# A change to a kernel

A Trainium2 kernel in Tile. Each change is traced through the code before it is run; then its result is given, and at the end why.

## The inputs

From the reference program:

~~~python
D_MODEL = 1024
BATCH = 1
SEQ = 2048
DEPTH = 1
CTX_LEN = 256
GRID_W = 64
D_MIX = D_MODEL
D_CONV = D_MIX // 4
CONV_K = 31
D_SSM = D_MIX // 2
SSM_HEAD_DIM = 64
SSM_HEADS = D_SSM // SSM_HEAD_DIM
SSM_GROUPS = 2
SSM_STATE = 128
SSM_CONV_K = 4
SSM_CHUNK = 64
D_XBC = D_SSM + 2 * SSM_GROUPS * SSM_STATE
D_POOL = D_MIX - D_CONV - D_SSM
POOL_WINDOWS = (2, 4, 8, 16)
POOL_GROUP = D_POOL // len(POOL_WINDOWS)
D_FF = 2816
FFN_K = 3
IN_SPLITS = (D_CONV, 2 * D_CONV, 2 * D_CONV + D_SSM, 2 * D_CONV + D_SSM + D_XBC, 2 * D_CONV + D_SSM + D_XBC + 2 * SSM_HEADS)
IN_COLS = IN_SPLITS[-1] + D_POOL
N_MOD = 6
DEEPNORM_ALPHA = (2.0 * DEPTH) ** 0.25
DEEPNORM_BETA = (8.0 * DEPTH) ** -0.25
LN_EPS = 1e-5
RMS_EPS = 1e-5
DT_MIN = 1e-3
DT_MAX = 1e-1
kernel_name = 'hybrid_conv_ssd_pool_dit_block'
F32 = jnp.float32
~~~

The reference program's inputs, by name, type and shape:

~~~text
x: float32 [1, 2048, 1024]
c: float32 [1, 1024]
ctx: float32 [1, 256, 1024]
c_ctx: float32 [1024]
w_mod: float32 [1, 1024, 6144]
b_mod: float32 [1, 6144]
w_in: float32 [1, 1024, 2320]
conv_dw_w: float32 [1, 31, 256]
conv_dw_b: float32 [1, 256]
conv_ln_g: float32 [1, 256]
conv_ln_b: float32 [1, 256]
conv_pw_w: float32 [1, 256, 256]
conv_pw_b: float32 [1, 256]
ssm_conv_w: float32 [1, 2, 4, 1024]
ssm_conv_b: float32 [1, 2, 1024]
ssm_dt_bias: float32 [1, 2, 8]
ssm_A_log: float32 [1, 2, 8]
ssm_D: float32 [1, 2, 8]
ssm_norm_g: float32 [1, 512]
pool_w: float32 [1, 4, 64, 64]
pool_scale: float32 [1, 256]
w_out: float32 [1, 1024, 1024]
ln1_g: float32 [1, 1024]
ln1_b: float32 [1, 1024]
w_up: float32 [1, 1024, 5632]
ffn_dw_w: float32 [1, 3, 3, 2816]
ffn_dw_b: float32 [1, 2816]
w_down: float32 [1, 2816, 1024]
ln2_g: float32 [1, 1024]
ln2_b: float32 [1, 1024]
~~~

## The kernel

This version passes the check below. Parts that the changes do not touch are left out, as marked.

~~~python
from contextlib import ExitStack
import concourse.bass as bass
import concourse.tile as tile
from concourse import mybir
from concourse.masks import make_identity
F32 = mybir.dt.float32
F32R = mybir.dt.float32r
AL = mybir.AluOpType
AF = mybir.ActivationFunctionType
PSUM = bass.MemoryType.PSUM
P = 128
SEQ = 2048
CTX = 256
D = 1024
KD = D // P
DSSM = 512
DFF = 2816
NF = DFF // P
CH = 512
NCH = SEQ // CH
NSUB = CH // P
HEADS = 8
TAPS = 31
ALPHA = 2.0 ** 0.25
LN_EPS = 1e-5
RMS_EPS = 1e-5
GW = 64
SB = 2
CUT = 704
YB = 3
LAG = TAPS // 2
COLS = [
# ... lines 33 to 36 left out
COFF = {}
# ... lines 38 to 41 left out
NCOL = _o
class Kern:
    def __init__(self, tc, t, scratch):
        self.tc, self.nc, self.t, self.s = tc, tc.nc, t, scratch
    def run(self):
        tc, t = self.tc, self.t
        with ExitStack() as es:
            self.cp = es.enter_context(tc.tile_pool(name="cp", bufs=1))
            self.wp = es.enter_context(tc.tile_pool(name="wp", bufs=2))
            self.lp = es.enter_context(tc.tile_pool(name="lp", bufs=2))
            ea, eb = ExitStack(), ExitStack()
            self.banks(ea, (("mm", 3), ("cc", 1), ("si", 1), ("so", 2), ("lo", 1)))
            self.consts()
            self.cbs = ExitStack()
            e1, e2, e3, e4, e5 = (ExitStack() for _ in range(5))
            self.sp = e1.enter_context(tc.tile_pool(name="sp", bufs=2, side="right"))
            self.ssd_consts()
            self.pc = e5.enter_context(tc.tile_pool(name="pc", bufs=2, side="right"))
            self.mod_first()
            self.p1 = e4.enter_context(tc.tile_pool(name="p1", bufs=2))
            e7 = ExitStack()
            self.ph = e7.enter_context(tc.tile_pool(name="ph", bufs=12))
            self.sd = [self.p1, self.p1]
            tail, side = self.sweep1()
            e5.close()
            e7.close()
            self.p2 = e2.enter_context(self.right("p2"))
            self.ngr = self.row(self.p2, t["norm_row"], "ngr")
            cat = [None] * 8
            with self.right("ss") as self.sd[1]:
                for _ in self.merge(tail, self.bwd(NCH - 1, cat, NSUB), side):
                    pass
            e4.close()
            ea.close()
            self.banks(eb, (("mm", 3), ("cv", 2), ("si", 1), ("so", 1), ("lo", 1)))
            self.p3 = e3.enter_context(tc.tile_pool(name="p3", bufs=2, reuse_waits="tile"))
            for _ in self.mix(NCH - 1, cat):
                pass
            self.ffn_pre()
            hs = self.ffn_h2(NCH - 1)
            for c in reversed(range(1, NCH)):
                side = self.back(c - 1)
                for f, _ in enumerate(self.ffn_up(c, hs)):
                    next(side, None)
                    if c == NCH - 1 or f % 2:
                        next(side, None)
                for _ in side:
                    pass
                hs = self.ffn_h2(c - 1)
            e2.close()
            e1.close()
            self.pd = es.enter_context(tc.tile_pool(name="pd", bufs=1, side="right", reuse_waits="tile"))
            wd = []
            for f, _ in enumerate(self.ffn_up(0, hs)):
                if f % 2:
                    wd.append(self.down_w(0, f // 2))
            e3.close()
            eb.close()
            self.dn = es.enter_context(tc.tile_pool(name="dn", bufs=8, space=PSUM, reuse_waits="tile"))
            self.p4 = es.enter_context(tc.tile_pool(name="p4", bufs=2, reuse_waits="tile"))
            self.ffn_rows()
            self.ffn_down(wd)
    def right(self, name):
        return self.tc.tile_pool(name=name, bufs=2, side="right", reuse_waits="tile")
    def merge(self, *gens):
        gens = list(gens)
        while gens:
            for g in list(gens):
                if next(g, gens) is gens:
                    gens.remove(g)
            yield
    def banks(self, es, what):
        for n, b in what:
            setattr(self, n, es.enter_context(self.tc.tile_pool(name=n, bufs=b, space=PSUM, reuse_waits="tile")))
    def bank(self, pool, name):
        return pool.tile([P, 512], F32, tag="b", name=name)
    def col(self, n, i):
        return self.cols[:, COFF[n] + i : COFF[n] + i + 1]
    def split(self, src, hi, lo):
        nc = self.nc
        nc.scalar.activation(hi, src, AF.Copy)
        nc.gpsimd.tensor_tensor(lo, src, hi.bitcast(F32), AL.subtract)
    def load_w(self, src, name):
        w = self.wp.tile([P, 1024], F32, tag="wraw", name=f"wr_{name}")
        hi = self.wp.tile([P, 1024], F32R, tag="whi", name=f"wh_{name}", bufs=3)
        lo = self.wp.tile([P, 1024], F32R, tag="wlo", name=f"wl_{name}", bufs=3)
        self.nc.sync.dma_start(w.rearrange("p (k t) -> p k t", k=2) if len(src.shape) == 3 else w, src)
        self.split(w, hi, lo)
        return hi, lo
    def mm3(self, out, a, b, first, last):
        nc = self.nc
        nc.tensor.matmul(out, a[0], b[0], start=first, stop=False)
        nc.tensor.matmul(out, a[0], b[1], start=False, stop=False)
        nc.tensor.matmul(out, a[1], b[0], start=False, stop=last)
    def rstd(self, out, var, pool, n, name, scale=1.0, eps=LN_EPS, np_=P):
        nc = self.nc
        v = pool.tile([P, n], F32, tag=f"rv{n}", name=f"rv_{name}")[:np_]
        nc.vector.tensor_scalar(v, var, scale, eps, AL.mult, AL.add)
        r = pool.tile([P, n], F32, tag=f"rr{n}", name=f"rr_{name}")[:np_]
        nc.gpsimd.tensor_tensor(r, v, self.mhalf[:np_, 0:1].to_broadcast([np_, n]), AL.pow)
        q = pool.tile([P, n], F32, tag=f"rq{n}", name=f"rq_{name}")[:np_]
        nc.vector.tensor_tensor(q, r, r, AL.mult)
        nc.vector.tensor_tensor(q, q, v, AL.mult)
        nc.vector.tensor_scalar(q, q, -0.5, 1.5, AL.mult, AL.add)
        nc.vector.tensor_tensor(out, r, q, AL.mult)
    def consts(self):
        nc, cp, t = self.nc, self.cp, self.t
        self.cols = cp.tile([P, NCOL], F32, name="cols")
        nc.sync.dma_start(self.cols, t["cols"])
        self.ident = cp.tile([P, P], F32, name="ident")
        make_identity(nc, self.ident)
        self.mhalf = cp.tile([P, 1], F32, name="mhalf")
        nc.gpsimd.memset(self.mhalf, -0.5)
        self.modc = cp.tile([P, 16, 2], F32, name="modc")
        self.modc2 = cp.tile([P, 32], F32, name="modc2")
        self.h2s = cp.tile([P, 8], F32, name="h2s")
        self.h2b = cp.tile([P, 8], F32, name="h2b")
        self.s = dict(self.s)
    def ssd_consts(self):
        nc, sp, t = self.nc, self.sp, self.t
        one = dict(bufs=1)
        self.tri = sp.tile([P, 2, P], F32, name="tri", **one)
        self.ones = sp.tile([P, P], F32, name="ones", **one)
# ... lines 165 to 168 left out
        self.drow = sp.tile([P, 2, 8], F32, name="drow", **one)
        nc.sync.dma_start(self.drow, t["d_rows"].unsqueeze(0).to_broadcast([P, 2, 8]))
        self.dtb = sp.tile([P, 16], F32, name="dtb", **one)
        nc.sync.dma_start(self.dtb, t["dt_rows"][0:1, :].to_broadcast([P, 16]))
        self.Arow = sp.tile([P, 16], F32, name="Arow", **one)
# ... lines 174 to 176 left out
        self.acol = {}
        self.state = [None, None]
    def mod_first(self):
        nc, tc, cp, t = self.nc, self.tc, self.cp, self.t
        self.scol = cp.tile([P, 8, 2], F32, name="scol")
        nc.scalar.activation(self.scol.rearrange("p k m -> p (k m)"), self.cols[:, COFF["cs"] : COFF["cs"] + 16], AF.Silu)
        mc = self.modc.rearrange("p (g j) m -> p g j m", g=2)
        bm = self.cols[:, COFF["bmod"] : COFF["bmod"] + 16].rearrange("p (g j) -> p g j", g=2)
        with tc.tile_pool(name="pm", bufs=2) as pm:
            for q in range(2):
                js = slice(4 * q, 4 * q + 4)
                bank = self.bank(self.mm, f"mod{q}")
                acc = [pm.tile([P, 512], F32, tag=f"ma{m}", name=f"ma{q}_{m}", bufs=1) for m in range(2)]
                for k in range(KD):
                    w = pm.tile([P, 1024], F32, tag="wm", name=f"wm{q}_{k}", bufs=8)
                    nc.sync.dma_start(w, t["w_mod"][q, k])
                    nc.tensor.matmul(bank[0:2, :], self.scol[:, k, :], w[:, 512:1024], start=(k == 0), stop=(k == KD - 1))
                    for m in range(2):
                        sk = self.scol[:, k, m : m + 1]
                        if k == 0:
                            nc.vector.tensor_scalar(acc[m], w[:, 0:512], sk, 0.0, AL.mult, AL.add)
                        else:
                            nc.vector.scalar_tensor_tensor(acc[m], w[:, 0:512], sk, acc[m], AL.mult, AL.add)
                row = pm.tile([2, 512], F32, tag="mrow", name=f"mrow{q}")
                nc.scalar.activation(row, bank[0:2, :], AF.Copy)
                tp = self.bank(self.si, f"modT{q}")
                for j in range(4):
                    nc.tensor.transpose(tp[:, 2 * j : 2 * j + 2], row[:, j * P : (j + 1) * P], self.ident[0:2, 0:2])
                    for m in range(2):
                        o = 8 + 4 * j + 2 * m
                        nc.tensor.matmul(tp[:, o : o + 2], acc[m][:, j * P : (j + 1) * P], self.ones[:, 0:2], start=True, stop=True)
                bq = [bm[:, g, js].unsqueeze(2).to_broadcast([P, 4, 2]) for g in range(2)]
                nc.vector.tensor_tensor(mc[:, 0, js, :], tp[:, 8:24].rearrange("p (j m b) -> p j m b", m=2, b=2)[:, :, :, 0], bq[0], AL.add)
                nc.vector.scalar_tensor_tensor(mc[:, 1, js, :], tp[:, 0:8].rearrange("p (j m) -> p j m", m=2), 1.0, bq[1], AL.add, AL.add)
    def mod_half(self, q):
        nc, t, p1 = self.nc, self.t, self.p1
        acc = self.bank(self.lo, f"macp{q}")
        tot = self.p1.tile([P, 512], F32, tag="c31", name=f"macc{q}", bufs=3)
        for k in range(KD):
            w = self.p1.tile([P, 512], F32, tag="c31", name=f"wm2_{q}_{k}", bufs=3)
            nc.sync.dma_start(w, t["w_mod2"][q, k])
            sk = self.scol[:, k, 0:1]
            if k == 0:
                nc.vector.tensor_scalar(acc, w, sk, 0.0, AL.mult, AL.add)
            else:
                nc.vector.scalar_tensor_tensor(tot if k == KD - 1 else acc, w, sk, acc, AL.mult, AL.add)
        ps = self.bank(self.lo, f"modp{q}")
        for j in range(4):
            nc.tensor.matmul(ps[:, 2 * j : 2 * j + 2], tot[:, j * P : (j + 1) * P], self.ones[:, 0:2], start=True, stop=True)
        nc.vector.tensor_tensor(
            self.modc2[:, 4 * q : 4 * q + 4], ps[:, 0:8].rearrange("p (j m) -> p j m", m=2)[:, :, 0],
            self.cols[:, COFF["bmod"] + 16 + 4 * q : COFF["bmod"] + 20 + 4 * q], AL.add)
    def mod_finish(self):
        nc = self.nc
        s1 = self.modc2[:, 16:24]
        nc.vector.tensor_scalar(s1, s1, 1.0, 1.0, AL.mult, AL.add)
        g1 = self.cols[:, COFF["ln1_g"] : COFF["ln1_g"] + 8]
        b1 = self.cols[:, COFF["ln1_b"] : COFF["ln1_b"] + 8]
        nc.vector.tensor_tensor(self.h2s, s1, g1, AL.mult)
        nc.vector.tensor_tensor(self.h2b, s1, b1, AL.mult)
        nc.vector.tensor_tensor(self.h2b, self.h2b, self.modc2[:, 8:16], AL.add)
        self.g1a = self.cp.tile([P, 8], F32, name="g1a")
        nc.vector.tensor_scalar(self.g1a, self.modc2[:, 0:8], 1.0 / ALPHA, 0.0, AL.mult, AL.add)
        for r, o in ((1, 24),):
            tp = self.bank(self.mm, f"grT{r}")
            nc.tensor.transpose(tp[0:8, 0:P], self.modc2[:, o : o + 8], self.ident)
            gr = self.p1.tile([8, P], F32, tag="grow", name=f"grow{r}", bufs=1)
            nc.vector.tensor_copy(gr, tp[0:8, 0:P])
            nc.sync.dma_start(self.s[f"g{r + 1}"][0].rearrange("(a b) -> a b", b=P), gr)
    def make_h(self, src, n, m, name):
        nc, p1 = self.nc, self.p1
        hs = []
        for k in range(KD):
            x = self.pc.tile([P, 512], F32, tag="xr", name=f"x_{name}_{k}", bufs=3)
            nc.sync.dma_start(x[:, :n], src(k))
            hi = self.ph.tile([P, 512], F32R, tag="hhi", name=f"hhi_{name}_{k}", bufs=8)
            lo = self.ph.tile([P, 512], F32R, tag="hlo", name=f"hlo_{name}_{k}", bufs=8)
            nc.scalar.activation(x[:, :n], x[:, :n], AF.Identity, bias=self.modc[:, k, m : m + 1], scale=self.modc[:, 8 + k, m : m + 1])
            self.split(x[:, :n], hi[:, :n], lo[:, :n])
            hs.append((hi, lo))
        return hs
    def proj(self, w, hs, n, name, order=tuple(range(KD))):
        ps = self.bank(self.mm, f"ps_{name}")
        for k in order:
            a = [v[:, k * P : (k + 1) * P] for v in w]
            self.mm3(ps[:, :n], a, [v[:, :n] for v in hs[k]], k == order[0], k == order[-1])
        return ps
    def conv4(self, out, raw, lo, n, d, j, name):
        nc = self.nc
        acc = self.pc.tile([P, 515], F32, tag="cacc", name=f"ca_{name}", bufs=3)
        base = COFF["sc_w"] + (d * 8 + j) * 4
        for k in range(4):
            off = lo + (k if d == 0 else 3 - k)
            wk = self.cols[:, base + k : base + k + 1]
            if k == 0:
                nc.scalar.activation(acc[:, :n], raw[:, off : off + n], AF.Identity, bias=self.col("sc_b", d * 8 + j), scale=wk)
            else:
                nc.vector.scalar_tensor_tensor(acc[:, :n], raw[:, off : off + n], wk, acc[:, :n], AL.mult, AL.add)
        nc.scalar.activation(out, acc[:, :n], AF.Silu)
    def dt_path(self, hs, n, key, name):
        nc, sp = self.nc, self.sp
# ... lines 278 to 281 left out
        raw = self.p1.tile([40, 512], F32, tag="dtraw", name=f"dtr_{name}", bufs=1)
# ... lines 283 to 287 left out
        def tl(tag, cols=64, bufs=1):
            return (self.p1 if tag[2] == "_" else sp).tile([P, cols], F32, tag=tag, name=f"{tag}_{name}", bufs=bufs)
        x, e, q, s_, s2 = tl("dt_x"), tl("dt_e"), tl("dt_q"), tl("dt_s"), tl("dt_s2")
        V = nc.vector
# ... lines 292 to 312 left out
        def v4(v):
            return v.rearrange("p (d s h) -> p d s h", d=2, s=ns)
# ... lines 315 to 327 left out
        exf = sp.tile([P, 3, w], F32, tag=f"ex{key}", name=f"ex_{name}", bufs=1)
# ... lines 329 to 335 left out
        if key == "x":
            return None
        rows = self.p1.tile([32, 2, P], F32, tag="arows", name=f"ar_{name}", bufs=1)
        V.tensor_copy(rows[0:nh], cps[0:nh, 256:512].rearrange("p (d l) -> p d l", d=2))
        return rows
    def ssd_in(self, d, key, s, ui, off, want_y, name):
# ... lines 342 to 344 left out
        def hb(v):
            return v.unsqueeze(2).to_broadcast([P, 8, 64])
        def h3(v):
            return v.rearrange("p (h e) -> p h e", h=8)
        r = {}
        if want_y:
            E = self.sd[d].tile([P, 8, P], F32, tag="E", name=f"E_{name}", bufs=SB)
# ... lines 352 to 361 left out
        btm = self.sd[d].tile([P, 256], F32, tag="btm", name=f"btm_{name}", bufs=SB)
        nc.scalar.activation(btm, bps[:, 0:256], AF.Copy)
        if want_y:
            gtm = self.sd[d].tile([P, 2, P], F32, tag="gtm", name=f"gtm_{name}", bufs=2)
# ... lines 366 to 372 left out
        xde = self.sd[d].tile([P, 512], F32, tag="xde", name=f"xde_{name}", bufs=SB)
        nc.vector.tensor_tensor(h3(xde), h3(xps), hb(ex[:, 2, d, s, :]), AL.mult)
        if want_y:
            xdt = self.sd[d].tile([P, 512], F32, tag="xdt", name=f"xdt_{name}", bufs=SB)
            nc.vector.tensor_tensor(h3(xdt), h3(xps), hb(dt[:, d, s, :]), AL.mult)
            xD = self.sd[d].tile([P, 512], F32, tag="xD", name=f"xD_{name}", bufs=SB)
# ... lines 379 to 384 left out
    def ssd_out(self, d, key, s, r, name):
        nc, sp = self.nc, self.sp
        dt, cum, ex = self.acol[key]
        def hb(v):
            return v.unsqueeze(2).to_broadcast([P, 8, 64])
        def h3(v):
            return v.rearrange("p (h e) -> p h e", h=8)
# ... lines 392 to 395 left out
        new = (sp if d else self.p1).tile([P, 512], F32, tag=f"state{d}", name=f"state_{name}")
        if st is None:
            nc.vector.tensor_copy(new, sps)
        else:
# ... lines 400 to 402 left out
        if "E" not in r:
            return None
        yo = self.bank(self.so, f"yo_{name}")
        for g in range(2):
            nc.tensor.matmul(yo[:, g * 256 : (g + 1) * 256], r["C"][g], st[:, g * 256 : (g + 1) * 256], start=True, stop=True)
        y = self.sd[d].tile([P, 512], F32, tag="y", name=f"y_{name}", bufs=NSUB if d else 2)
# ... lines 409 to 415 left out
    def ctx_part(self):
        nc, t, p1 = self.nc, self.t, self.p1
        n = CTX
        hs = self.make_h(lambda k: t["ctxT"][k], n, 1, "ctx")
        uf = []
        for j in range(6):
            ps = self.proj(self.load_w(t["w_x"][j], f"cx{j}"), hs, n, f"cx{j}")
            raw = self.pc.tile([P, 518], F32, tag="raw", name=f"raw_cx{j}", bufs=3)
# ... lines 424 to 426 left out
            f = self.p1.tile([P, 512], F32, tag="uf", name=f"uf_cx{j}", bufs=8)
# ... lines 428 to 432 left out
            for d, s, o in ((0, i, i * P), (1, 1 - i, n + (1 - i) * P)):
                nm = f"c{d}_{i}"
                self.ssd_out(d, "x", s, self.ssd_in(d, "x", s, uf, o, False, nm), nm)
    def sweep1(self):
        nc, t, p1 = self.nc, self.t, self.p1
        wd = self.pc.tile([P, 512], F32, tag="xr", name="wd_raw", bufs=3)[:, 0:320].rearrange("p (k c) -> p k c", k=8)
        nc.sync.dma_start(wd, t["w_dt"])
        hi = p1.tile([P, 8, 40], F32R, name="wd_hi", bufs=1)
        lo = p1.tile([P, 8, 40], F32R, name="wd_lo", bufs=1)
        self.split(wd, hi, lo)
        self.wdt = (hi, lo)
        self.pw = self.sp.tile([P, 2, 256], F32, name="pw", bufs=1)
        nc.sync.dma_start(self.pw, t["conv_pw_w"].rearrange("(k p) c -> p k c", p=P))
        self.plw = self.sp.tile([P, 2, P], F32, name="plw", bufs=1)
        nc.sync.dma_start(self.plw, t["pool_w"])
        self.pedge = self.sp.tile([P, 2, 16], F32, name="pedge", bufs=1)
        nc.sync.dma_start(self.pedge, t["pool_edge"])
        self.ctx_part()
        self.hal = None
        zero = p1.tile([P, LAG], F32, name="zero", bufs=1)
        nc.gpsimd.memset(zero, 0.0)
        for q in range(4):
            for o in (0, LAG + SEQ):
                nc.sync.dma_start(self.s["br"][q, :, o : o + LAG], zero)
        side = self.mods()
        for c in range(NCH):
            side = self.chunk(c, side)
        return side
    def mods(self):
        for q in range(8):
            self.mod_half(q)
            yield
        self.mod_finish()
    def scan_fwd(self, c, uf):
        ins = {}
        def fwd(s):
            ins[s] = self.ssd_in(0, c, s, uf, s * P, True, f"f{c}_{s}")
        def out(s):
            y = self.ssd_out(0, c, s, ins[s], f"f{c}_{s}")
            self.nc.sync.dma_start(self.s[f"yf{c}"][s * P : (s + 1) * P, :], y)
        fwd(0)
        yield
        for s in range(NSUB):
            if s + 1 < NSUB:
                fwd(s + 1)
                yield
            out(s)
            yield
    def chunk(self, c, side):
        nc, t, p1 = self.nc, self.t, self.p1
        n = CH
        last = c == NCH - 1
        def tick():
            next(side, None)
        hs = self.make_h(lambda k: t["xT"][k, :, c * CH : (c + 1) * CH], n, 0, f"c{c}")
        rows = self.dt_path(hs, n, c, f"c{c}")
        for d in range(2):
            nc.sync.dma_start(self.s[f"arow{c}"][d].rearrange("s h l -> (s h) l"), rows[:, d, :])
        tick()
        for _ in self.glu(c, hs):
            tick()
        conv = self.branches(c if last else c - 1, p1, self.cc) if c else None
        if c:
            side = self.merge(side, conv, conv)
        for _ in self.ppool(c, hs):
            tick()
        for _ in self.zproj(c, hs):
            tick()
        if c and not last:
            for _ in side:
                pass
        hal = None if last else p1.tile([P, 8, 3], F32, tag="hal", name=f"hal{c}")
        uf = [None] * 8
        for j in (4, 5, 6, 7, 0, 1, 2, 3):
            ps = self.proj(self.load_w(t["w_x"][j], f"x{c}_{j}"), hs, n, f"x{c}_{j}")
            raw = self.pc.tile([P, 518], F32, tag="raw", name=f"raw{c}_{j}", bufs=3)
            if c == 0:
                nc.gpsimd.memset(raw[:, 0:3], 0.0)
            else:
                nc.gpsimd.tensor_copy(raw[:, 0:3], self.hal[:, j, :])
            nc.scalar.activation(raw[:, 3:515], ps, AF.Copy)
            if last:
                nc.gpsimd.memset(raw[:, 515:518], 0.0)
            else:
                nc.gpsimd.tensor_copy(hal[:, j, :], raw[:, 512:515])
            f = self.p1.tile([P, 512], F32, tag="uf", name=f"uf{c}_{j}", bufs=8)
            self.conv4(f, raw, 0, n, 0, j, f"f{c}_{j}")
            uf[j] = f
            b = self.pc.tile([P, 515], F32, tag="ubc", name=f"ub{c}_{j}", bufs=2)
            i0 = 3 if c == 0 else 0
            m = 515 - i0 if last else 512 - i0
            self.conv4(b[:, :m], raw, i0, m, 1, j, f"b{c}_{j}")
            t0 = c * CH - 3 + i0
            nc.sync.dma_start(self.s["ub"][j, :, t0 : t0 + m], b[:, :m])
            if c == 0:
                tick()
        self.hal = hal
        if c == 0:
            for _ in side:
                pass
        scan = self.scan_fwd(c, uf)
        return (scan, conv) if last else scan
    def glu(self, c, hs):
        nc, t, p1, n = self.nc, self.t, self.p1, CH
        gl = p1.tile([P, 2, CH], F32, tag="gl", name=f"gl{c}")
        for j in range(2):
            pg = self.proj(self.load_w(t["w_x"][10 + j], f"g{c}_{j}"), hs, n, f"g{c}_{j}")
            sg = p1.tile([P, 512], F32, tag="z", name=f"sg{c}_{j}")
            yield
            nc.scalar.activation(sg, pg, AF.Tanh, scale=0.5)
            nc.vector.tensor_scalar(sg, sg, 0.5, 0.5, AL.mult, AL.add)
            pv = self.proj(self.load_w(t["w_x"][8 + j], f"a{c}_{j}"), hs, n, f"a{c}_{j}")
            nc.vector.tensor_tensor(gl[:, j, :], pv, sg, AL.mult)
            nc.sync.dma_start(self.s["br"][j, :, LAG + c * CH : LAG + (c + 1) * CH], gl[:, j, :])
            yield
    def ppool(self, c, hs):
        nc, t, p1, n = self.nc, self.t, self.p1, CH
        pb = p1.tile([P, 2, CH], F32, tag="gl", name=f"pb{c}")
        for j in range(2):
            pp = self.proj(self.load_w(t["w_x"][12 + j], f"p{c}_{j}"), hs, n, f"p{c}_{j}")
            nc.scalar.activation(pb[:, j, :], pp, AF.Copy)
            nc.sync.dma_start(self.s["br"][2 + j, :, LAG + c * CH : LAG + (c + 1) * CH], pb[:, j, :])
            yield
    def zproj(self, c, hs):
        nc, t, p1, n = self.nc, self.t, self.p1, CH
        zt = []
        for j in range(4):
            pz = self.proj(self.load_w(t["w_x"][14 + j], f"z{c}_{j}"), hs, n, f"z{c}_{j}")
            z = p1.tile([P, 512], F32, tag="zt", name=f"zt{c}_{j}", bufs=4)
            nc.scalar.activation(z, pz, AF.Copy)
            zt.append(z)
            yield
        for i in range(4):
            tp = self.bank(self.lo, f"zT{c}_{i}")
            for j in range(4):
                nc.tensor.transpose(tp[:, j * P : (j + 1) * P], zt[j][:, i * P : (i + 1) * P], self.ident)
            z = p1.tile([P, 512], F32, tag="z", name=f"zs{c}_{i}", bufs=2)
            nc.scalar.activation(z, tp, AF.Silu)
            nc.sync.dma_start(self.s[f"zs{c}"][i * P : (i + 1) * P, :], z)
            yield
    def branches(self, c, cb, bank):
        nc = self.nc
        t0 = c * CH
        def win(q):
            b = cb.tile([P, 2, CH + 2 * LAG], F32, tag="win", name=f"win{c}_{q}", bufs=1)
            nc.sync.dma_start(b, self.s["br"][2 * q : 2 * q + 2, :, t0 : t0 + CH + 2 * LAG].rearrange("j p t -> p j t"))
            return b
        yield from self.conv_branch(c, cb, win(0), bank)
        b = win(1)
        for j in range(2):
            self.pool_branch(c, cb, b, j)
            yield
    def keep(self, cb, ps, c, q, **kw):
        y = cb.tile([P, 512], F32, tag="cvt", name=f"ya{c}_{q}")
        self.nc.scalar.activation(y, ps, **kw)
        self.nc.sync.dma_start(self.s[f"yac{c}"][q], y)
    def conv_branch(self, c, cb, gl, bank):
        nc = self.nc
        accs = []
        for j in range(2):
            w = [self.col("dw_w", j * TAPS + k) for k in range(TAPS)]
            out = cb.tile([P, CH], F32, tag="c31", name=f"c31_{c}_{j}", bufs=3)
            acc = self.bank(bank, f"c31p_{c}_{j}") if bank else out
            nc.scalar.activation(acc, gl[:, j, 0:CH], AF.Identity, bias=self.col("dw_b", j), scale=w[0])
            for k in range(1, TAPS):
                nc.vector.scalar_tensor_tensor(out if k == TAPS - 1 else acc, gl[:, j, k : k + CH], w[k], acc, AL.mult, AL.add)
                if k % 6 == 0:
                    yield
            accs.append(out)
        mv = self.lp.tile([P, 4, 2], F32, tag="cmv", name=f"cmv{c}")
        cv = []
        for q in (0, 2):
            tp = self.bank(self.lo, f"ct{c}_{q}")
            for s in range(2):
                for j in range(2):
                    o = s * 256 + j * P
                    nc.tensor.transpose(tp[:, o : o + P], accs[j][:, (q + s) * P : (q + s + 1) * P], self.ident)
            v = cb.tile([P, 512], F32, tag="cvt", name=f"ctv{c}_{q}")
            nc.scalar.activation(v, tp, AF.Copy)
            for s in range(2):
                x = v[:, s * 256 : (s + 1) * 256]
                cv.append(x)
                st = self.lp.tile([P, 6], F32, tag="cst", name=f"cst{c}_{q}_{s}")
                nc.vector.bn_stats(st, x)
                nc.vector.bn_aggr(mv[:, q + s, :], st)
        rs = self.lp.tile([P, 4], F32, tag="crs", name=f"crs{c}")
        self.rstd(rs, mv[:, :, 1], self.lp, 4, f"c{c}")
        for s in range(4):
            nc.vector.tensor_scalar(cv[s], cv[s], mv[:, s, 0:1], rs[:, s : s + 1], AL.subtract, AL.mult)
        yield
        for j in range(2):
            bt = self.bank(self.lo, f"cb{c}_{j}")
            for s in range(4):
                nc.tensor.transpose(bt[:, s * P : (s + 1) * P], cv[s][:, j * P : (j + 1) * P], self.ident)
            nc.scalar.activation(accs[j], bt, AF.Silu, bias=self.col("ln_b", j), scale=self.col("ln_g", j))
        yield
        for m in range(2):
            ps = self.bank(self.lo, f"pw{c}_{m}")
            for k in range(2):
                nc.tensor.matmul(ps, self.pw[:, k, m * P : (m + 1) * P], accs[k], start=(k == 0), stop=(k == 1))
            self.keep(cb, ps, c, m, func=AF.Identity, bias=self.col("pw_b", m), scale=1.0)
        yield
    def pool_branch(self, c, cb, pb, j):
        nc = self.nc
        G = nc.gpsimd
        n = CH
        b = pb[:, j, :]
        s2 = cb.tile([P, 544], F32, tag="ps2", name=f"ps2_{c}_{j}", bufs=1)
        s4 = cb.tile([P, 544], F32, tag="ps4", name=f"ps4_{c}_{j}", bufs=1)
        def dbl(dst, src, i0, m, sh, p0=0):
            G.tensor_tensor(dst[p0:, i0 : i0 + m], src[p0:, i0 : i0 + m], src[p0:, i0 + sh : i0 + sh + m], AL.add)
        if j == 0:
            dbl(s2, b, 13, n + 2, 1)
            dbl(s4, s2, 13, n, 2, 64)
            parts = [(0, s2, 14), (64, s4, 13)]
        else:
            dbl(s2, b, 7, n + 14, 1)
            dbl(s4, s2, 7, n + 12, 2)
            dbl(s2, s4, 7, n + 8, 4)
            dbl(s4, s2, 7, n, 8, 64)
            parts = [(0, s2, 11), (64, s4, 7)]
        r = cb.tile([P, CH], F32, tag="c31", name=f"pr{c}_{j}", bufs=3)
        for p0, sm, off in parts:
            pr = slice(p0, p0 + 64)
            if c == 0:
                nc.vector.tensor_tensor(sm[pr, off : off + 8], sm[pr, off : off + 8], self.pedge[pr, j, 0:8], AL.mult)
            if c == NCH - 1:
                e = off + n - 8
                nc.vector.tensor_tensor(sm[pr, e : e + 8], sm[pr, e : e + 8], self.pedge[pr, j, 8:16], AL.mult)
            nc.vector.scalar_tensor_tensor(r[pr, :], sm[pr, off : off + n], self.cols[pr, COFF["p_inv"] + j : COFF["p_inv"] + j + 1], b[pr, LAG : LAG + n], AL.mult, AL.subtract)
        ps = self.bank(self.lo, f"pl{c}_{j}")
        nc.tensor.matmul(ps, self.plw[:, j, :], r, start=True, stop=True)
        self.keep(cb, ps, c, 2 + j, func=AF.Copy, scale=self.col("p_scale", j))
    def row(self, pool, src, name):
        n = src.shape[-1]
        r = pool.tile([P, n], F32, name=name, bufs=1)
        self.nc.sync.dma_start(r, src.to_broadcast([P, n]))
        return r
    def back(self, c):
        cat = [None] * 8
        if c == NCH - 2:
            self.cb = self.cbs.enter_context(self.right("cb"))
            side = self.branches(c, self.cb, None)
        else:
            side = iter(())
        with self.right("ss") as self.sd[1]:
            yield from self.merge(self.bwd(c, cat, 0), side, side)
        self.cbs.close()
        yield from self.mix(c, cat)
    def yac(self, c, cat):
        nc = self.nc
        for j in (0, 1, 6, 7):
            yr = self.mx.tile([P, 512], F32, tag="yac", name=f"yac{c}_{j}")
            nc.sync.dma_start(yr, self.s[f"yac{c}"][j if j < 2 else j - 4])
            hi = self.mx.tile([P, 512], F32R, tag="yah", name=f"yah{c}_{j}", bufs=4)
            lo = self.mx.tile([P, 512], F32R, tag="yal", name=f"yal{c}_{j}", bufs=4)
            self.split(yr, hi, lo)
            cat[j] = (hi, lo)
    def bwd(self, c, cat, lag):
        nc, p2 = self.nc, self.p2
        ybh = p2.tile([P, 4, 512], F32R, tag="ybh", name=f"ybh{c}", bufs=1)
        ybl = p2.tile([P, 4, 512], F32R, tag="ybl", name=f"ybl{c}", bufs=1)
        for i in range(4):
            cat[2 + i] = (ybh[:, i, :], ybl[:, i, :])
        ins = {}
        def first(s):
            t0 = c * CH + s * P
            u = self.sd[1].tile([P, 8, P], F32, tag="ur", name=f"ubr{c}_{s}")
            nc.scalar.dma_start(u, self.s["ub"][:, :, t0 : t0 + P].rearrange("j p t -> p j t"))
            ins[s] = self.ssd_in(1, c, s, [u[:, j, :] for j in range(8)], 0, True, f"b{c}_{s}")
        def scan(s):
            ins[s] = self.ssd_out(1, c, s, ins[s], f"b{c}_{s}")
        def rest(s):
            nm = f"{c}_{s}"
            rs_ = slice(s * P, (s + 1) * P)
            yf = p2.tile([P, 512], F32, tag="yf", name=f"yfr{nm}", bufs=YB)
            nc.sync.dma_start(yf, self.s[f"yf{c}"][rs_, :])
            zs = p2.tile([P, 512], F32, tag="yf", name=f"zsr{nm}", bufs=YB)
            nc.sync.dma_start(zs, self.s[f"zs{c}"][rs_, :])
            nc.vector.tensor_tensor(yf, yf, ins[s], AL.add)
            nc.vector.tensor_tensor(yf, yf, zs, AL.mult)
            sq = p2.tile([P, 1], F32, tag="sq", name=f"sq{nm}")
            nc.scalar.activation(zs, yf, AF.Square, accum_out=sq)
            rs = p2.tile([P, 1], F32, tag="yrs", name=f"yrs{nm}")
            self.rstd(rs, sq, p2, 1, f"y{nm}", scale=1.0 / DSSM, eps=RMS_EPS)
            nc.vector.scalar_tensor_tensor(yf, yf, rs, self.ngr, AL.mult, AL.mult)
            tp = self.bank(self.lo, f"yt{nm}")
            for i in range(4):
                nc.tensor.transpose(tp[:, i * P : (i + 1) * P], yf[:, i * P : (i + 1) * P], self.ident)
            tp3 = tp.rearrange("p (i l) -> p i l", i=4)
            ts = slice(s * P, (s + 1) * P)
            nc.scalar.activation(ybh[:, :, ts], tp3, AF.Copy)
            nc.vector.tensor_tensor(ybl[:, :, ts], tp3, ybh[:, :, ts].bitcast(F32), AL.subtract)
        order = list(reversed(range(NSUB)))
        first(order[0])
        yield
        for n, s in enumerate(order):
            if n + 1 < NSUB:
                first(order[n + 1])
                yield
            scan(s)
            if not lag:
                rest(s)
            yield
        for s in order if lag else ():
            rest(s)
            yield
    def mix(self, c, cat):
        with self.right("mx") as self.mx:
            self.yac(c, cat)
            if c < NCH - 1:
                yield
                yield
            yield from self.mix_rows(c, cat)
    def mix_rows(self, c, cat):
        nc, t = self.nc, self.t
        cs = slice(c * CH, (c + 1) * CH)
        xs = self.mx.tile([P, 4, 1024], F32, tag="xt", name=f"xt{c}", bufs=1)
        def turn(f):
            tp = self.bank(self.lo, f"rT{c}_{f}")
            for i in range(4):
                nc.tensor.transpose(tp[:, i * P : (i + 1) * P], rt[f][:, i * P : (i + 1) * P], self.ident)
            nc.scalar.activation(xs[:, :, f * P : (f + 1) * P], tp.rearrange("p (i l) -> p i l", i=4), AF.Copy)
        rt = []
        for f in range(8):
            x = self.mx.tile([P, 512], F32, tag="rt", name=f"rt{c}_{f}", bufs=2)
            nc.sync.dma_start(x, t["xT"][f, :, cs])
            ps = self.proj(self.load_w(t["w_o"][f], f"o{c}_{f}"), cat, CH, f"o{c}_{f}", (0, 1, 6, 7, 2, 3, 4, 5))
            nc.vector.scalar_tensor_tensor(x, ps, self.g1a[:, f : f + 1], x, AL.mult, AL.add)
            rt.append(x)
            if f:
                turn(f - 1)
            yield
        turn(7)
        for i in range(4):
# ... lines 768 to 770 left out
            nc.sync.dma_start(self.s[f"x1n{c}"][i * P : (i + 1) * P, :], x)
        yield
        for f in range(8):
            tp = self.bank(self.lo, f"ht{c}_{f}")
            for i in range(4):
                nc.tensor.transpose(tp[:, i * P : (i + 1) * P], xs[:, i, f * P : (f + 1) * P], self.ident)
            h = self.lp.tile([P, 512], F32, tag="ctv", name=f"h2_{c}_{f}")
            nc.scalar.activation(h, tp, AF.Identity, bias=self.h2b[:, f : f + 1], scale=self.h2s[:, f : f + 1])
            nc.sync.dma_start(self.s[f"h2T{c}"][f], h)
            if f % 4 == 3:
                yield
    def ln_stat(self, x, pool, name, eps=LN_EPS):
        nc = self.nc
        st = pool.tile([P, 2, 6], F32, tag="lst", bufs=4, name=f"st_{name}")
        for h in range(2):
            nc.vector.bn_stats(st[:, h, :], x[:, h * 512 : (h + 1) * 512])
        mv = pool.tile([P, 2], F32, tag="lmv", bufs=4, name=f"mv_{name}")
        nc.vector.bn_aggr(mv, st)
        rs = pool.tile([P, 1], F32, tag="lrs", bufs=4, name=f"rs_{name}")
        self.rstd(rs, mv[:, 1:2], pool, 1, name, eps=eps)
        return mv, rs
    def ffn_pre(self):
        nc, p3 = self.nc, self.p3
        self.gbuf = []
        for i in range(3):
            g = p3.tile([P, 12, 66], F32, name=f"gbuf{i}", bufs=1)
            nc.gpsimd.memset(g, 0.0)
            self.gbuf.append(g)
        self.gi = 0
    def ffn_rows(self):
        nc, t, p4 = self.nc, self.t, self.p4
        self.g2r = self.row(p4, self.s["g2"], "g2r")
        self.agr = self.row(p4, t["ln_rows"][0:1, :], "agr")
        self.abr = self.row(p4, t["ln_rows"][1:2, :], "abr")
        for r in (self.agr, self.abr):
            nc.gpsimd.tensor_scalar(r, r, ALPHA, 0.0, AL.mult, AL.add)
        self.l2g = self.row(p4, t["ln_rows"][2:3, :], "l2g")
        self.l2b = self.row(p4, t["ln_rows"][3:4, :], "l2b")
    def ffn_h2(self, c):
        nc, p3 = self.nc, self.p3
        n = CH if c == NCH - 1 else CH + P
        hs = []
        for k in range(KD):
            h = p3.tile([P, CH + P], F32, tag="h2r", name=f"h2r{c}_{k}")
            nc.sync.dma_start(h[:, 0:CH], self.s[f"h2T{c}"][k])
            if n > CH:
                nc.sync.dma_start(h[:, CH:n], self.s[f"h2T{c + 1}"][k, :, 0:P])
            hi = p3.tile([P, CH + P], F32R, tag="h2h", name=f"h2h{c}_{k}", bufs=11)
            lo = p3.tile([P, CH + P], F32R, tag="h2l", name=f"h2l{c}_{k}", bufs=11)
            self.split(h[:, :n], hi[:, :n], lo[:, :n])
            hs.append((hi, lo))
        return hs
    def ffn_up(self, c, hs):
        nc, t, p3 = self.nc, self.t, self.p3
        n = CH if c == NCH - 1 else CH + P
        v0 = P if c else 0
        spans = [(v0, n - v0)] if c else [(0, n // 2), (n // 2, n // 2)]
        for f in range(NF):
            G = self.gbuf[self.gi % 3]
            self.gi += 1
            if c < NCH - 1:
                car = p3.tile([P, 3, GW], F32, tag="car", name=f"car{c}_{f}", bufs=3)
                nc.sync.dma_start(car, self.s[f"gc{c + 1}"][f])
            w = self.load_w(t["w_up"][f, 0], f"ug{c}_{f}")
            ps = self.bank(self.mm, f"ug{c}_{f}")
            for k in range(KD):
                self.mm3(ps, [v[:, k * P : (k + 1) * P] for v in w], [v[:, 0:CH] for v in hs[k]], k == 0, k == KD - 1)
            nc.scalar.activation(G[:, 1:9, 1:65], ps.rearrange("p (r w) -> p r w", w=GW), AF.Copy)
            if c < NCH - 1:
                nc.gpsimd.tensor_copy(G[:, 9:12, 1:65], car)
            if c:
                nc.sync.dma_start(self.s[f"gc{c}"][f], G[:, 1:4, 1:65])
            accf = p3.tile([P, CH + P], F32, tag="fg", name=f"fg{c}_{f}")
            wc = [self.col("f_w", f * 9 + i) for i in range(9)]
            for o, m in spans:
                r0, nr = 1 + o // GW, m // GW
                acc = self.bank(self.cv, f"fa{c}_{f}_{o}")[:, :m].rearrange("p (r w) -> p r w", w=GW)
                nc.scalar.activation(acc, G[:, r0 : r0 + nr, 1:65], AF.Identity, bias=self.col("f_b", f), scale=wc[4])
                for i in range(9):
                    if i != 4:
                        dr, dc = r0 - 1 + i // 3, i % 3
                        nc.vector.scalar_tensor_tensor(acc, G[:, dr : dr + nr, dc : dc + GW], wc[i], acc, AL.mult, AL.add)
                nc.scalar.activation(accf[:, o - v0 : o - v0 + m], acc.rearrange("p r w -> p (r w)"), AF.Gelu_apprx_tanh)
            w = self.load_w(t["w_up"][f, 1], f"uv{c}_{f}")
            g = p3.tile([P, CH + P], F32, tag="g", name=f"g{c}_{f}", bufs=3)
            for o, m in spans:
                ps = self.bank(self.mm, f"uv{c}_{f}_{o}")[:, :m]
                for k in range(KD):
                    self.mm3(ps, [v[:, k * P : (k + 1) * P] for v in w], [v[:, o : o + m] for v in hs[k]], k == 0, k == KD - 1)
                nc.vector.tensor_tensor(g[:, o - v0 : o - v0 + m], ps, accf[:, o - v0 : o - v0 + m], AL.mult)
            nc.sync.dma_start(self.s[f"gs{c}"][f, :, v0:CH], g[:, 0 : CH - v0])
            if n > CH:
                nc.sync.dma_start(self.s[f"gs{c + 1}"][f, :, 0:P], g[:, CH - v0 : n - v0])
            yield
    def down_w(self, hf, kp):
        nc = self.nc
        w = self.wp.tile([P, 1024], F32, tag="wraw", name=f"wr_d{hf}_{kp}")
        hi = self.pd.tile([P, 1024], F32R, tag="dh", name=f"dh{hf}_{kp}", bufs=NF // 2)
        lo = self.pd.tile([P, 1024], F32R, tag="dl", name=f"dl{hf}_{kp}", bufs=NF // 2)
        nc.sync.dma_start(w, self.t["w_dn"][hf, kp])
        self.split(w, hi, lo)
        return hi, lo
    def ffn_down(self, wd):
        nc, p4 = self.nc, self.p4
        part = {}
        for hf in range(2):
            hsl = slice(hf * 512, (hf + 1) * 512)
            for c in reversed(range(NCH)):
                end = hf == 1 and c == 0
                acc = [self.bank(self.dn, f"d{c}_{hf}_{i}") for i in range(4)]
                rs, late = [], []
                for kp in range(NF // 2):
                    if len(wd) <= kp:
                        wd.append(self.down_w(hf, kp))
                    g = self.load_w(self.s[f"gs{c}"][2 * kp : 2 * kp + 2].rearrange("k p t -> p k t"), f"g{c}_{hf}_{kp}")
                    for kk in range(2):
                        k = kp * 2 + kk
                        ks = slice(kk * 512, (kk + 1) * 512)
                        a, b = [v[:, ks] for v in g], [v[:, ks] for v in wd[kp]]
                        if end and k >= NF - 3:
                            late.append((k, a, b))
                            continue
                        for i in range(4):
                            self.mm3(acc[i], [v[:, i * P : (i + 1) * P] for v in a], b, k == 0, k == NF - 1)
                    if hf == 1 and kp == 4:
                        for i in range(4):
                            rs.append(self.res_row(c, i))
                if late:
                    with self.tc.manual_schedule(engines={mybir.EngineType.PE}):
                        for i in range(4):
                            for k, a, b in late:
                                self.mm3(acc[i], [v[:, i * P : (i + 1) * P] for v in a], b, False, k == NF - 1)
                for i in range(4):
                    if hf == 0:
                        m = part[c, i] = p4.tile([P, 512], F32, tag="part", name=f"fm{c}_{i}", bufs=16)
                        nc.vector.tensor_tensor(m, acc[i], self.g2r[:, hsl], AL.mult)
                    else:
                        r = rs[i]
                        nc.vector.tensor_tensor(r[:, 0:512], r[:, 0:512], part[c, i], AL.add)
                        m = p4.tile([P, 512], F32, tag="fm", name=f"fn{c}_{i}")
                        nc.vector.tensor_tensor(m, acc[i], self.g2r[:, hsl], AL.mult)
                        (nc.gpsimd if end else nc.vector).tensor_tensor(r[:, hsl], r[:, hsl], m, AL.add)
                if hf == 1:
# ... lines 914 to 916 left out
    def res_row(self, c, i):
        nc = self.nc
        r = self.p4.tile([P, 1024], F32, tag="r1", name=f"r1_{c}_{i}", bufs=4)
        nc.sync.dma_start(r, self.s[f"x1n{c}"][i * P : (i + 1) * P, :])
        nc.vector.tensor_tensor(r, r, self.agr, AL.mult)
        nc.vector.tensor_tensor(r, r, self.abr, AL.add)
        return r
    def finish_row(self, c, i, r):
# ... lines 925 to 930 left out
        else:
            nb = self.lp.tile([P, 1], F32, tag="lnb", name=f"nb{c}_{i}")
# ... lines 933 to 938 left out
SCRATCH = {
    "ub": (8, P, SEQ), "g1": (1, D), "g2": (1, D), "br": (4, P, SEQ + 2 * LAG),
}
for _c in range(NCH):
    SCRATCH.update({
        f"yf{_c}": (CH, DSSM), f"zs{_c}": (CH, DSSM), f"yac{_c}": (4, P, CH), f"h2T{_c}": (8, P, CH),
# ... lines 945 to 948 left out
    def a(n):
        return np.asarray(inp[n], dtype=np.float32) if np.asarray(inp[n]).dtype != np.float32 else np.asarray(inp[n])
    def colt(v):
        return v.reshape(-1, P).T
    def mt(w):
        return w.reshape(KD, P, -1, P).transpose(2, 1, 0, 3)
    def pairs(w):
        k = w.shape[0] // P
        return w.reshape(k // 2, 2, P, w.shape[1]).transpose(0, 2, 1, 3)
# ... lines 958 to 1017 left out
def build(arrays, debug=()):
    import concourse.bacc as bacc
    nc = bacc.Bacc("TRN2", target_bir_lowering=False, num_devices=1, dynamic_dma_scratch_size=1024)
    t = {k: nc.dram_tensor(f"in_{k}", v.shape, F32, kind="ExternalInput").ap() for k, v in arrays.items()}
    t["out"] = nc.dram_tensor("out_0", (SEQ, D), F32, kind="ExternalOutput").ap()
    with tile.TileContext(nc, schedule_with_timeline_sim=True) as tc:
        with tc.tile_pool(name="scr", bufs=1, space=bass.MemoryType.DRAM) as dp:
            s = {}
            for k, shape in SCRATCH.items():
                if k in debug:
                    s[k] = nc.dram_tensor(f"dbg_{k}", shape, F32, kind="ExternalOutput").ap()
                else:
                    s[k] = dp.tile(list(shape), F32, name=f"scr_{k}")
            Kern(tc, t, s).run()
    return nc
def kernel(**inputs):
    from concourse.bass_utils import run_bass_kernel_spmd
    arrays = layout(inputs)
    nc = build(arrays)
    r = run_bass_kernel_spmd(nc, [{f"in_{k}": v for k, v in arrays.items()}], core_ids=[0])
    return r.results[0]["out_0"].reshape(1, SEQ, D)
~~~

## The check

Each version is built for the chip and then run in the instruction-level simulator with its race detector on. The run must end, and the outputs must be finite and agree with the reference within bounds. A version can fail by a data race, a semaphore race, a deadlock, NaN or inf, wrong values, a read of memory that it has not written, or a refusal by the build. The simulator fills memory that was never written with NaN and refuses most reads of bytes that still belong to an earlier tile. Tile gives a tile its slot at its first write; tiles of one tag take their slots in the order in which the code first writes them, while other ready work may be reordered; a deadlock over slots is found when the kernel is built. The race detector takes semaphore waits and drains, with what follows from them, as order. Queue order serves between TensorE's matmuls and transposes, except in the row-tile case below; on another engine it does not order a compute instruction's write after an earlier compute instruction's read, whatever the distance. It also counts as data races, when nothing orders them, two engines on one PSUM bank and 32-partition quadrant, reads included; two matmuls from different row tiles of one tiling mode into one bank and quadrant; and two Pool instructions in which different Q7 cores both read or both write the same 16 partitions, the cores being counted from each operand's start partition. A wait on an engine's compute instruction covers its earlier compute instructions. Most reads of SBUF or PSUM bytes last written under another tensor's name are refused, padding included.

## Change 1, to the kernel above

~~~diff
--- before.py
+++ after.py
@@ -79,12 +79,17 @@
                 pass
             self.ffn_pre()
             hs = self.ffn_h2(NCH - 1)
+            cb = e2.enter_context(self.right("cb"))
+            convs = [self.branches(c, cb, None) for c in reversed(range(NCH - 1))]
             for c in reversed(range(1, NCH)):
                 side = self.back(c - 1)
                 for f, _ in enumerate(self.ffn_up(c, hs)):
                     next(side, None)
                     if c == NCH - 1 or f % 2:
                         next(side, None)
+                    for _ in range(2 if len(convs) == NCH - 1 else 1):
+                        if convs and next(convs[0], self) is self:
+                            convs.pop(0)
                 for _ in side:
                     pass
                 hs = self.ffn_h2(c - 1)
@@ -210,7 +215,7 @@
                 nc.vector.scalar_tensor_tensor(mc[:, 1, js, :], tp[:, 0:8].rearrange("p (j m) -> p j m", m=2), 1.0, bq[1], AL.add, AL.add)
     def mod_half(self, q):
         nc, t, p1 = self.nc, self.t, self.p1
-        acc = self.bank(self.lo, f"macp{q}")
+        acc = self.bank(self.cc, f"macp{q}")
         tot = self.p1.tile([P, 512], F32, tag="c31", name=f"macc{q}", bufs=3)
         for k in range(KD):
             w = self.p1.tile([P, 512], F32, tag="c31", name=f"wm2_{q}_{k}", bufs=3)
@@ -220,6 +225,9 @@
                 nc.vector.tensor_scalar(acc, w, sk, 0.0, AL.mult, AL.add)
             else:
                 nc.vector.scalar_tensor_tensor(tot if k == KD - 1 else acc, w, sk, acc, AL.mult, AL.add)
+        return tot
+    def mod_sum(self, q, tot):
+        nc = self.nc
         ps = self.bank(self.lo, f"modp{q}")
         for j in range(4):
             nc.tensor.matmul(ps[:, 2 * j : 2 * j + 2], tot[:, j * P : (j + 1) * P], self.ones[:, 0:2], start=True, stop=True)
@@ -459,9 +467,15 @@
             side = self.chunk(c, side)
         return side
     def mods(self):
+        late = None
         for q in range(8):
-            self.mod_half(q)
-            yield
+            acc = self.mod_half(q)
+            yield
+            if late:
+                self.mod_sum(*late)
+            late = (q, acc)
+        yield
+        self.mod_sum(*late)
         self.mod_finish()
     def scan_fwd(self, c, uf):
         ins = {}
@@ -491,8 +505,8 @@
         tick()
         for _ in self.glu(c, hs):
             tick()
-        conv = self.branches(c if last else c - 1, p1, self.cc) if c else None
-        if c:
+        conv = self.branches(c, p1, self.cc) if last else None
+        if last:
             side = self.merge(side, conv, conv)
         for _ in self.ppool(c, hs):
             tick()
@@ -524,8 +538,7 @@
             self.conv4(b[:, :m], raw, i0, m, 1, j, f"b{c}_{j}")
             t0 = c * CH - 3 + i0
             nc.sync.dma_start(self.s["ub"][j, :, t0 : t0 + m], b[:, :m])
-            if c == 0:
-                tick()
+            tick()
         self.hal = hal
         if c == 0:
             for _ in side:
@@ -596,9 +609,11 @@
             nc.scalar.activation(acc, gl[:, j, 0:CH], AF.Identity, bias=self.col("dw_b", j), scale=w[0])
             for k in range(1, TAPS):
                 nc.vector.scalar_tensor_tensor(out if k == TAPS - 1 else acc, gl[:, j, k : k + CH], w[k], acc, AL.mult, AL.add)
-                if k % 6 == 0:
+                if k % 4 == 0:
                     yield
             accs.append(out)
+            yield
+        yield
         mv = self.lp.tile([P, 4, 2], F32, tag="cmv", name=f"cmv{c}")
         cv = []
         for q in (0, 2):
@@ -619,6 +634,7 @@
         self.rstd(rs, mv[:, :, 1], self.lp, 4, f"c{c}")
         for s in range(4):
             nc.vector.tensor_scalar(cv[s], cv[s], mv[:, s, 0:1], rs[:, s : s + 1], AL.subtract, AL.mult)
+        yield
         yield
         for j in range(2):
             bt = self.bank(self.lo, f"cb{c}_{j}")
@@ -670,14 +686,8 @@
         return r
     def back(self, c):
         cat = [None] * 8
-        if c == NCH - 2:
-            self.cb = self.cbs.enter_context(self.right("cb"))
-            side = self.branches(c, self.cb, None)
-        else:
-            side = iter(())
         with self.right("ss") as self.sd[1]:
-            yield from self.merge(self.bwd(c, cat, 0), side, side)
-        self.cbs.close()
+            yield from self.bwd(c, cat, 0)
         yield from self.mix(c, cat)
     def yac(self, c, cat):
         nc = self.nc
~~~

### Trace

1. Hunks in order.
 - run: opens a right-side pool `cb` in e2 and makes three generators `branches(2)`, `branches(1)`, `branches(0)`. They are advanced in the ffn_up loop, 2 steps per f while all three remain, then 1.
 - mod_half: accumulator moves from bank `lo` to `cc`, and `tot` is returned. The sum part becomes `mod_sum`, on `lo`.
 - mods: `mod_sum(q)` is issued one step late, after `mod_half(q+1)`.
 - chunk: `branches` is now made only for the last chunk, and the merge happens only there.
 - chunk: `tick()` now runs in every chunk's w_x loop.
 - conv_branch: yields at k % 4, one after each j, one after the loop, and one more after the normalisation.
 - back: no `cb`, no merge with branches, no `cbs.close()`.

2. mods: can slots run out? Tag "c31" has 3 slots in p1. `tot(q)` is first written at k = 7 and is now read after `mod_half(q+1)`. At that half's k = 7, the live tiles are tot(q), w(q+1,7) and tot(q+1), which is three. The matmuls of `mod_sum(q)` need only tot(q), `ones` and a `lo` bank, none of them held by mod_half(q+1). The accumulator in `cc` (one buffer) ends its life at the k = 7 instruction that writes `tot`, so the next half can take it. Chunk 0 exhausts mods, and `branches` first uses `cc` in chunk 3. This closes.

3. mod_finish still follows the last `mod_sum`, so `modc2[:, 28:32]` is written before use. `self.ones` comes from ssd_consts, as before. Operands are unchanged in kind: VectorE writes fp32 to PSUM with one PSUM input and one SBUF input, which is legal.

4. Chunk 3: does scan(2) end before the uf slots turn over? scan_fwd has 8 yields, and ppool and zproj give 2 + 8 = 10 ticks, so it is done before the w_x loop. For conv(3), `win(0)` reads br[0:2], and glu(3) was traced before `side = self.merge(side, conv, conv)`. `win(1)` comes after all of conv_branch, when both ppool ticks are long past. Extra ticks on a finished side are harmless through `next(side, None)`. The leftover of conv(3) is drained by run's merge with bwd(3), before `mix(NCH - 1, cat)` reads yac3. This closes.

5. Space on the right side. Formerly `cb` lived beside `ss` and closed before `mx` opened; now it lives beside `mx` too. Printed ss tiles: ur 8192, E 8192, btm 2048, gtm 2048, xde 4096, xdt 4096, xD 4096, y 8192, together 40960 bytes. mx: xt 16384, rt 4096, yac 4096, yah 8192, yal 8192, together 40960. So cb + mx is no larger than the old cb + ss, from the printed tiles (ssd_in and ssd_out are partly left out). The pool stack order stays p2, cb, then ss or mx, last in first out. No shortage.

6. Who writes yac0, yac1 and yac2 now? Only `keep`, called from `branches`. The chunk hunk removed the sweep's branches(0) and branches(1), and the back hunk removed branches(2), which used to be merged with bwd and completed before `mix`. The sole remaining source is the `convs` list. Question: does conv(2) reach `keep` before `mix(2)` reads yac2?

7. Count conv(2). Per j, k = 4, 8, 12, 16, 20, 24, 28 give 7 yields, plus one after `accs.append(out)`, so 8; two j make 16. The yield after the loop is number 17. After normalisation come 18 and 19, and after the `bt` loop 20. The `pw` loop, which calls `keep(cb, ps, c, m, ...)`, runs on next 21. The pool parts write quarters 2 and 3 on nexts 22 and 23, and next 24 ends it.

8. Count back(2), driven in the loop with c = 3. `bwd(2, cat, 0)` yields once after `first(order[0])`, then 2 for each of n = 0, 1, 2 and 1 for n = 3: eight yields. On the ninth next, bwd ends, mix opens mx and `self.yac(c, cat)` runs before mix's own yields. With c == NCH - 1 there are two side nexts per f: f = 0 does 1 and 2, f = 3 does 7 and 8, and f = 4 begins with the ninth.

9. In each f, side is advanced before convs. At the start of f = 4 conv(2) has had 2 × 4 = 8 nexts, so it has only finished the first j of conv_branch. Its `keep` lines come at next 21, in f = 10. Hence `nc.sync.dma_start(yr, self.s[f"yac{c}"][...])` for yac2 is traced about six f iterations before any write of yac2. Dependencies are taken from program order, so the read has no producer to wait on; the later write would instead be ordered after the read. All four quarters are affected.

10. Can anything else have filled yac2? SCRATCH makes each `yac{_c}` a separate DRAM tile. sweep1 zero-fills only the edges of `br`, and the last chunk's branches writes yac3. Nothing does.

11. The next round, c = 2: conv(2) is popped on next 24, the second step of f = 11. conv(1) then gets one step for f = 12..21, so 10. back(1) gets 1 next on even f and 2 on odd, so its ninth falls at f = 5; conv(1) then stands at 15, short of 21. yac1 is read unwritten as well. This second fault does not depend on the first.

12. PSUM: the FFN-phase branches use `bank=None` and `lo`, both available in eb's pools. The ss and mx tiles are opened and closed inside back's generator, drained before the loop moves on. No other fault appears.

13. Ranking. Both early reads are certain on every schedule, since trace order fixes them; yac2 is met first. The bytes of a scratch DRAM tile are read with no earlier write, which the simulator treats as unwritten memory. Read through anyway, they would be NaN entering the w_o projection, and a refusal at build is a smaller possibility. The forecast is a read of never-written memory at yac2.

Verdict before the run: it reads memory that it has not written, or goes out of bounds (chance of passing: 3 in 100).

### Result

The version produced NaN or inf.

~~~text
NonfiniteError: scr_yac2_79 has 65536 nan elements, 100%
~~~

## Trying a fix

Steps 8 and 9 found it: scr_yac2_79 is the scratch tile yac2, and its 65536 NaN elements, 100%, are one whole 128 by 512 quarter, read before any keep wrote it. Steps 10 and 11 hold too. The repair must finish each chunk's branches before its mix.

~~~diff
--- before.py
+++ after.py
@@ -83,5 +83,5 @@
             convs = [self.branches(c, cb, None) for c in reversed(range(NCH - 1))]
             for c in reversed(range(1, NCH)):
-                side = self.back(c - 1)
+                side = self.back(c - 1, convs)
                 for f, _ in enumerate(self.ffn_up(c, hs)):
                     next(side, None)
@@ -685,8 +685,11 @@
         self.nc.sync.dma_start(r, src.to_broadcast([P, n]))
         return r
-    def back(self, c):
+    def back(self, c, convs):
         cat = [None] * 8
         with self.right("ss") as self.sd[1]:
             yield from self.bwd(c, cat, 0)
+        while len(convs) > c:
+            for _ in convs.pop(0):
+                pass
         yield from self.mix(c, cat)
     def yac(self, c, cat):
~~~

The list holds more than c generators exactly while conv(c) is unfinished, so the loop traces every keep of chunk c before yac reads. Conv(2) has 16 nexts left to drain, conv(1) stands at 23 and conv(0) at 22 when theirs comes. All end before e2 closes cb. The drain holds no bank across steps and adds no tile. What remains is space beside mx, where left-out lines count, and a hidden race among reordered Pool work; passing is likely. Chance of passing: 85 in 100.

The patched version passed the check.

The pass confirms the cause and that one drain placed before `mix` serves all three chunks; the patched version was not run on a chip. It cures the fault: every `keep` of chunk c is now traced before its load. What it gives up is some stepping: the last 16 nexts of conv(2), and the last 1 and 2 of conv(1) and conv(0), are traced in one run each. The forecast's "space beside mx" gave no trouble here.

## Why change 1 failed

Tile takes a dependency from the traced program, so a load must be traced after the write that it needs; a read traced first has no producer to wait on. The rule comes from Tile's dependency tracking, and the order from the code. Before the change `branches(2)` was merged with `bwd` and drained before `mix`, and chunks 1 and 2 drained `branches(0)` and `branches(1)`. A chip would be harmed too (not run): the load would take whatever the scratch DRAM held.

The trace in hindsight. Steps 7 to 9 decided it and hold: 21 against 8. Recounted and true as well: 40960 bytes twice, 8 `bwd` yields, f = 4, f = 10, and 15 in step 11.

Step 4 is false where it says "The leftover of conv(3) is drained by run's merge". Ten ticks give 20 nexts and the `w_x` ticks allow up to 16 more, so conv(3) ends at its 24th next inside the last chunk and leaves nothing over.

Step 12 is false where it says "No other fault appears". In the failing version conv(1) ends at f = 13 of c = 2, conv(0) gets 8 steps there and stands at 13 when `back(0)` makes its ninth next, so `yac0` is read early too. The patched version has none of the three early reads.

The result settles step 13: NaN was reported, not a refusal. Step 5 leaned on the partly left-out `ssd_in` and `ssd_out`.

To carry over. When a producer generator is moved from a drained merge to its own stepping, either drain it before the consumer's first read or count, for every chunk, the nexts to its last write and to that read, because Tile orders a read only after writes already traced.
